# A change to a kernel

A Trainium2 kernel in Tile. Each change is traced through the code before it is run; then its result is given, and at the end why.

## The inputs

From the reference program:

~~~python
D_MODEL = 1024
BATCH = 1
SEQ = 512
DEPTH = 1
HG_WIDTH = 512
HG_HEAD_DIM = 128
HG_HEADS = HG_WIDTH // HG_HEAD_DIM
HG_CHUNK = 64
S5_WIDTH = 512
S5_GROUP = 16
S5_GROUPS = S5_WIDTH // S5_GROUP
S5_STATE = 64
DT_MIN = 1e-3
DT_MAX = 1e-1
D_FF = 2816
CONV_WIDTH = 3
PLE_DIM = 256
N_BRANCH = 2
N_IN = 4 * HG_WIDTH + S5_WIDTH + N_BRANCH * D_MODEL
SPLITS = (HG_WIDTH, 2 * HG_WIDTH, 3 * HG_WIDTH, 4 * HG_WIDTH,
          4 * HG_WIDTH + S5_WIDTH, 4 * HG_WIDTH + S5_WIDTH + D_MODEL)
EPS = 1e-6
kernel_name = "hybrid_hgrn2_s5_gated_block"
_first_inputs = setup_inputs
_narrow_inputs = setup_inputs
~~~

The reference program's inputs, by name, type and shape:

~~~text
x: float32 [1, 512, 1024]
p: float32 [1, 1, 512, 256]
norm_mix_g: float32 [1, 1024]
w_in: float32 [1, 1024, 4608]
hg_lb_logits: float32 [2, 512]
hg_norm_g: float32 [1, 128]
s5_lambda_re: float32 [1, 32, 64]
s5_lambda_im: float32 [1, 32, 64]
s5_log_dt: float32 [1, 32]
s5_b_re: float32 [1, 32, 64, 16]
s5_b_im: float32 [1, 32, 64, 16]
s5_c_re: float32 [1, 32, 16, 64]
s5_c_im: float32 [1, 32, 16, 64]
s5_d: float32 [1, 512]
s5_glu_w: float32 [1, 512, 512]
s5_glu_b: float32 [1, 512]
w_branch_hg: float32 [1, 512, 1024]
w_branch_s5: float32 [1, 512, 1024]
w_out: float32 [1, 1024, 1024]
norm_ffn_g: float32 [1, 1024]
w_up: float32 [1, 1024, 5632]
conv_w: float32 [1, 3, 5632]
conv_b: float32 [1, 5632]
w_down: float32 [1, 2816, 1024]
norm_ple_g: float32 [1, 1024]
w_ple_gate: float32 [1, 1024, 1024]
w_ple_proj: float32 [1, 256, 1024]
norm_final_g: float32 [1024]
~~~

## The kernel

This version passes the check below. Parts that the changes do not touch are left out, as marked.

~~~python
import math
from contextlib import ExitStack
import concourse.bass as bass
import concourse.tile as tile
from concourse import mybir
from concourse._compat import with_exitstack
F32 = mybir.dt.float32
F32R = mybir.dt.float32r
I32 = mybir.dt.int32
AF = mybir.ActivationFunctionType
ALU = mybir.AluOpType
PSUM = bass.MemoryType.PSUM
DRAM = bass.MemoryType.DRAM
P = 128
T = 512
D = 1024
KD = D // P
FF = 2816
NJ = FF // P
HEADS = 4
CH = 64
NCH = T // CH
L = 8
NC5 = T // L
GP = 16
CW = 1024
EPS = 1e-6
LOOK = 2
NWARM = 9
WAIT = {
# ... lines 31 to 40 left out
ORDER = "h0 v h1 g0 h2 g1 g2 h3 g3 g4 g5 g6 g7".split()
TWO_PI = 2.0 * math.pi
# ... lines 43 to 45 left out
MAGIC = 12582912.0
O_F, O_Q, O_I, O_OG, O_U, O_GH, O_GS = 512, 0, 1024, 1536, 2048, 2560, 3584
def weight_plan():
    plan = []
    add = lambda *parts: plan.append(list(parts))
# ... lines 51 to 81 left out
    for k0 in range(0, KD, 2):
        for c in (0, 512):
            add(("w_ple_gate", k0, 2, [(c, 512)]))
    return plan
def chunk_size(parts):
    return sum(nk * sum(w for _, w in cols) for _, _, nk, cols in parts)
SMALL = [("hg_g", 1), ("lb", 8), ("lr", GP), ("li", GP), ("ldt", GP), ("glu_b", 4),
         ("g_ffn", 8), ("conv_w", 3 * 2 * NJ), ("conv_b", 2 * NJ), ("g_ple", 8), ("ident", P)]
OFF = {}
# ... lines 91 to 94 left out
NSMALL = _o
@with_exitstack
def hybrid_kernel(ctx: ExitStack, tc: tile.TileContext, a):
    nc = tc.nc
    V, S, G, E = nc.vector, nc.scalar, nc.gpsimd, nc.tensor
    def bc(ap, *shape):
        return ap.to_broadcast(list(shape))
    ctx.enter_context(tc.manual_schedule(engines={mybir.EngineType.PE}))
    cp = ctx.enter_context(tc.tile_pool(name="consts", bufs=1))
    wp = ctx.enter_context(tc.tile_pool(name="wstream", bufs=1))
    ap_ = ctx.enter_context(tc.tile_pool(name="acts", bufs=1))
    psm = ctx.enter_context(tc.tile_pool(name="psmain", bufs=4, space=PSUM))
    pss = ctx.enter_context(tc.tile_pool(name="pssmall", bufs=4, space=PSUM))
    dp = ctx.enter_context(tc.tile_pool(name="scratch", bufs=1, space=DRAM))
    def main_ps(name):
        return psm.tile([P, 512], F32, tag="main", name=name)
    def small_ps(name):
        return pss.tile([P, 512], F32, tag="small", name=name)
    sm = cp.tile([P, NSMALL], F32, name="sm")
    gmix = cp.tile([P, KD], F32, name="gmix")
    ident = sm[:, OFF["ident"]:OFF["ident"] + P]
    ones = cp.tile([P, P], F32, name="ones")
    epsb = cp.tile([P, 1], F32, name="epsb")
    epsb2 = cp.tile([P, 1], F32, name="epsb2")
    def small(name, j=0, w=1):
        return sm[:, OFF[name] + j: OFF[name] + j + w]
    clock = [0.0]
    sides = []
    def tick():
        for sd in list(sides):
            if sd[0] <= clock[0]:
                d = next(sd[1], None)
                if d is None:
                    sides.remove(sd)
                else:
                    sd[0] = clock[0] + d
    def side(gen, delay=0.0):
        sides.append([clock[0] + delay, gen])
        return sides[-1]
    def finish(sd):
        if sd in sides:
            for _ in sd[1]:
                pass
            sides.remove(sd)
    def mm(out, w, x, start=True, stop=True, **kw):
        E.matmul(out, w, x, start=start, stop=stop, **kw)
        clock[0] += max(w.shape[-1], x.shape[-1]) * 1.7e-3
    plan = weight_plan()
    n_stream = len(plan) - 8
    wstate = {"next": 0, "off": 0, "ready": []}
    split_w_ = {}
    def split_w(i):
        split_w_.pop(i)()
    early = {}
    def w_chunk(i, off):
        n = chunk_size(plan[i])
        return a["W"][off: off + P * n].rearrange("(p n) -> p n", p=P)
    def load_early(i, t):
        early[i] = t
        nc.sync.dma_start(early[i], w_chunk(i, P * sum(chunk_size(p) for p in plan[:i])))
    def emit_w(dst=None):
        i = wstate["next"]
        n = chunk_size(plan[i])
        off = wstate["off"]
        wst = early.pop(i, None)
        if wst is None:
            wst = wp.tile([P, CW], F32, tag="wst", bufs=2, name=f"wst{i}")
            nc.sync.dma_start(wst[:, :n], w_chunk(i, off))
        if dst:
            whi, wlo = dst
        else:
            whi = wp.tile([P, CW], F32R, tag="whi", bufs=LOOK + 1, name=f"whi{i}")
            wlo = wp.tile([P, CW], F32R, tag="wlo", bufs=LOOK + 1, name=f"wlo{i}")
        def do():
            split(whi[:, :n], wlo[:, :n], wst[:, :n])
        if i < 3:
            split_w_[i] = do
        else:
            with tc.high_priority():
                do()
        wstate["off"] += P * n
        wstate["next"] += 1
        return whi, wlo
    def prefetch_w():
        while len(wstate["ready"]) < LOOK + 1 and wstate["next"] < n_stream:
            wstate["ready"].append(emit_w())
    def get_w():
        prefetch_w()
        return wstate["ready"].pop(0)
    def mm3(out, w, x, start, stop):
        (wh, wl), (xh, xl) = w, x
        E.matmul(out, wh, xh, start=start, stop=False)
        E.matmul(out, wh, xl, start=False, stop=False)
        E.matmul(out, wl, xh, start=False, stop=stop)
        clock[0] += 0.65
        tick()
    def cols(w, kk, width, c0, n=P):
        return tuple(t[:, kk * width + c0: kk * width + c0 + n] for t in w)
    def split(hi, lo, src):
        S.activation(hi, src, AF.Copy)
        V.tensor_tensor(out=lo, in0=src, in1=hi.bitcast(F32), op=ALU.subtract)
    def act_pair(name):
        return (ap_.tile([P, KD, T], F32R, tag="ahi", name=name + "h"),
                ap_.tile([P, KD, T], F32R, tag="alo", name=name + "l"))
    def rows(x, k):
        return tuple(t[:, k, :] for t in x)
    big = tc.alloc_tile_pool(name="big", bufs=8)
    def bigt(name):
        return big.tile([P, 2, T], F32, tag="big", name=name)
    yp = tc.alloc_tile_pool(name="yhg", bufs=1, side="right")
    hp = tc.alloc_tile_pool(name="hg", bufs=1, side="right")
    sp = tc.alloc_tile_pool(name="s5", bufs=1)
    ph = hp.tile([P, CH + T], F32, name="ph")
    hmask, smask = ph[:, 0:CH].bitcast(I32), ph[:, CH:CH + T]
    s5p = sp.tile([P, 4 * GP * 16 + 20], F32, name="s5p")
    bcp = s5p[:, 0:1024].rearrange("p (i g q) -> p i g q", i=4, g=GP)
    d16, e16 = s5p[:, 1024:1028], s5p[:, 1028:1044]
    scT = [hp.tile([P, 4, P], F32, name=f"scT{i}") for i in range(2)]
    Bbr = sp.tile([P, GP, 32], F32, name="Bbr")
    Bbi = sp.tile([P, GP, 32], F32, name="Bbi")
    st = sp.tile([P, 2, 4, 2, NC5], F32, name="st")
    zk = sp.tile([P, 4, 112], F32, tag="Hr", name="zk")
# ... lines 217 to 219 left out
    with tc.manual_schedule():
# ... lines 221 to 223 left out
        def load_x(k0, nk):
            if nk == 1:
                nc.sync.dma_start(xs[k0], a["xT"][:, k0])
            else:
                nc.sync.dma_start(xs2[k0 // 2], a["xT"][:, k0:k0 + 2])
# ... lines 229 to 242 left out
        load_early(5, wp.tile([P, CW], F32, tag="wst", bufs=2, name="wst5"))
# ... lines 244 to 247 left out
        nc.sync.dma_start(ph, a["ph"])
        for t in (*scT, zk, st, Bbr, Bbi):
            G.memset(t, 0.0)
        warm = small_ps("warm")
        for _ in range(NWARM):
            E.matmul(warm[:, 0:P], ones, ones, start=True, stop=True)
        def split_x(k):
            xk, gk = xs[k], gmix[:, k:k + 1]
            S.activation(xg[0][:, k], xk, AF.Copy, scale=gk)
            V.scalar_tensor_tensor(out=xg[1][:, k], in0=xk, scalar=gk, in1=xg[0][:, k].bitcast(F32),
                                   op0=ALU.mult, op1=ALU.subtract)
        ss1 = cp.tile([P, 48], F32, name="ss1")[:, 0:4]
        def square_x(t):
            S.activation(xt[t], xt[t], AF.Square, accum_out=ss1[:, t:t + 1])
# ... lines 262 to 273 left out
    R1 = cp.tile([P, T], F32, name="R1")
    def rstd(r, ss, pool=None, tmp=None):
        n = r.shape[-1]
        v, y = tmp or [pool.tile([P, n], F32, tag=f"rs{i}", name=f"rs{i}") for i in range(2)]
        V.tensor_scalar(out=v, in0=ss, scalar1=1.0 / D, scalar2=EPS, op0=ALU.mult, op1=ALU.add)
        V.tensor_scalar(out=y.bitcast(I32), in0=v.bitcast(I32), scalar1=1, scalar2=None,
                        op0=ALU.logical_shift_right)
        V.tensor_scalar(out=r.bitcast(I32), in0=y.bitcast(I32), scalar1=-1, scalar2=0x5F3759DF,
                        op0=ALU.mult, op1=ALU.add)
        V.tensor_scalar_mul(v, v, 0.5)
        for _ in range(3):
            V.tensor_tensor(out=y, in0=r, in1=r, op=ALU.mult)
            V.tensor_tensor(out=y, in0=y, in1=v, op=ALU.mult)
            V.scalar_tensor_tensor(out=r, in0=y, scalar=1.5, in1=r, op0=ALU.subtract, op1=ALU.mult, reverse0=True)
    def token_rstd(r, sq, pool):
        ps = small_ps("psq")
        for t in range(4):
            mm(ps[:, t * 2:t * 2 + 2], sq[:, t * P:(t + 1) * P], ones[:, 0:2])
        rstd(r, ps[:, 0:8].rearrange("p (t i) -> p t i", i=2)[:, :, 0], pool)
    def bcast_tokens(R, r, pool):
        ps = small_ps("psR")
        for t in range(4):
            dg = pool.tile([P, P], F32, tag="dg", bufs=4, name="dg")
            V.tensor_scalar_mul(dg, ident, r[:, t:t + 1])
            mm(ps[:, t * P:(t + 1) * P], ones, dg)
        V.tensor_copy(R, ps)
    def dram_ap(t, off, dims):
        base = t[:]
        return bass.AP(base.tensor, base.offset + off, dims)
    yhg = tuple(yp.tile([P, 4, T], F32R, name=f"yhg{i}", align_bytes=512) for i in "hl")
    vt = [hp.tile([P, 512], F32, name=f"vt{t}") for t in range(4)]
    d_u = dp.tile([4, 16, 8, L * NC5], F32, name="d_u")
    d_k = dp.tile([4, 16, 8, 15 * 16], F32, name="d_k")
    d_y = dp.tile([4, 16, 8, L * NC5], F32, name="d_y")
    onesr = cp.tile([P, P], F32R, name="onesr")
    V.tensor_copy(onesr, ones)
    rr1 = cp.tile([P, 4], F32, name="rr1")
    def k_outer(name, out4, x, then=None):
        ps = [main_ps(f"{name}{m}") for m in range(4)]
        k = 0
# ... lines 314 to 324 left out
    def phase_u():
        u2 = []
        def done(m, ps):
            if m % 2 == 0:
                u2.append(bigt(f"uT{m}"))
            u = u2[-1][:, m % 2]
            V.tensor_tensor(out=u.rearrange("p (s c) -> p c s", s=L),
                            in0=ps.rearrange("p (c s) -> p c s", s=L),
                            in1=R1.rearrange("p (c s) -> p c s", s=L), op=ALU.mult)
            G.dma_start(d_u[m].rearrange("q g c -> g q c"), u)
        def r1_side():
            with tc.high_priority():
                rstd(rr1, ss1, cp)
            yield WAIT["r"][1]
            with tc.high_priority():
                bcast_tokens(R1, rr1, hp)
        r1 = side(r1_side(), WAIT["r"][0])
        def then():
            head_ps["f0"] = proj("pf0", small_ps)
            finish(r1)
        k_outer("psu", done, xg, then)
    def phase_v():
        ps = [main_ps(f"psv{t}") for t in range(4)]
        for k0 in range(0, KD, 2):
            w = get_w()
            for kk in range(2):
                k = k0 + kk
                for t in range(4):
                    mm3(ps[t], tuple(x[:, k, t * P:(t + 1) * P] for x in xg), cols(w, kk, 512, 0, 512),
                        k == 0, k == KD - 1)
        for t in range(4):
            S.activation(vt[t], ps[t], AF.Copy, scale=rr1[:, t:t + 1])
    lbt = hp.tile([P, 4], F32, name="lbt")
    olb = hp.tile([P, 4], F32, name="olb")
    def hg_setup():
        e = hp.tile([P, 2, 4], F32, name="lbe")
        mx = hp.tile([P, 4], F32, name="lbm")
        lb = small("lb", 0, 8).rearrange("p (r h) -> p r h", r=2)
        V.tensor_tensor(out=mx, in0=lb[:, 0], in1=lb[:, 1], op=ALU.max)
        V.tensor_tensor(out=e, in0=lb, in1=bc(mx.unsqueeze(1), P, 2, 4), op=ALU.subtract)
        S.activation(e, e, AF.Exp)
        V.tensor_tensor(out=mx, in0=e[:, 0], in1=e[:, 1], op=ALU.add)
        V.reciprocal(mx, mx)
        V.tensor_tensor(out=lbt, in0=e[:, 0], in1=mx, op=ALU.mult)
        V.tensor_scalar(out=olb, in0=lbt, scalar1=-1.0, scalar2=1.0, op0=ALU.mult, op1=ALU.add)
    def proj(name, pool=main_ps):
        w = get_w()
        ps = pool(name)
        for k in range(KD):
            mm3(ps, cols(w, k, P, 0), rows(xg, k), k == 0, k == KD - 1)
        return ps
    def hgt(tag, h, bufs=1, dt=F32):
        return hp.tile([P, T], dt, tag=tag, bufs=bufs, name=f"{tag}{h}")
    def ch(t):
        return t.rearrange("p (c i) -> p c i", i=CH)
    def pr(t):
        return t.rearrange("p (c r i) -> p c r i", i=CH, r=2)
    head_in, head_ps = {}, {}
    def head(h):
        res = []
        for nm in ("f", "q", "og"):
            ps = head_ps.pop(f"{nm}{h}", None) or proj(f"p{nm}{h}", main_ps if h else small_ps)
            t = hgt(nm, h, 2)
            V.tensor_tensor(out=t, in0=ps, in1=R1, op=ALU.mult)
            res.append(t)
        head_in[h] = res
    def hg_side(h):
        f, q, og = head_in[h]
        S.activation(f, f, AF.Sigmoid)
        sq = hgt("e2", h)
        S.activation(sq, q, AF.Sigmoid)
        so_ = hgt("e1", h)
        S.activation(so_, og, AF.Sigmoid)
        V.tensor_scalar(out=f, in0=f, scalar1=olb[:, h:h + 1], scalar2=lbt[:, h:h + 1],
                        op0=ALU.mult, op1=ALU.add)
        kk = hgt("kk", h)
        V.tensor_scalar(out=kk, in0=f, scalar1=-1.0, scalar2=1.0, op0=ALU.mult, op1=ALU.add)
        G.tensor_tensor(out=q, in0=q, in1=sq, op=ALU.mult)
        G.tensor_tensor(out=og, in0=og, in1=so_, op=ALU.mult)
        S.activation(f, f, AF.Ln)
        b = hgt("b", h)
        V.tensor_tensor_scan(out=b, data0=smask, data1=f, initial=0.0, op0=ALU.mult, op1=ALU.add)
        e1 = hgt("e1", h)
        e2 = hgt("e2", h)
        V.tensor_tensor(out=ch(e2), in0=ch(b), in1=bc(ch(b)[:, :, CH // 2:CH // 2 + 1], P, NCH, CH),
                        op=ALU.subtract)
        V.tensor_tensor(out=ch(f), in0=bc(ch(b)[:, :, CH - 1:CH], P, NCH, CH), in1=ch(b), op=ALU.subtract)
        S.activation(f, f, AF.Exp)
        S.activation(b, b, AF.Exp)
        S.activation(e1, e2, AF.Exp)
        S.activation(e2, e2, AF.Exp, scale=-1.0)
        kc = f
        V.tensor_tensor(out=kc, in0=f, in1=kk, op=ALU.mult)
        V.tensor_tensor(out=e2, in0=e2, in1=kk, op=ALU.mult)
        G.tensor_tensor(out=e1, in0=e1, in1=q, op=ALU.mult)
        V.tensor_tensor(out=q, in0=q, in1=b, op=ALU.mult)
        qa, ka, qb = e1, e2, q
        dec = ch(b)[:, :, CH - 1]
        d2 = hp.tile([P, 4], F32, tag="d2", name=f"d2_{h}")
        V.tensor_tensor(out=d2, in0=pr(b)[:, :, 0, CH - 1], in1=pr(b)[:, :, 1, CH - 1], op=ALU.mult)
        yield WAIT["hg"][h][0]
        psc = small_ps("psc")
        sc = scT[h % 2]
        HC = CH // 2
        for t in range(4):
            c0 = t * P
            mm(psc[0:CH, c0 + CH:c0 + P], kc[:, c0:c0 + CH], qb[:, c0 + CH:c0 + P])
            for n, x0 in ((CH, HC), (HC, 0)):
                for o in (CH, 0):
                    mm(psc[o:o + n, c0 + o + x0:c0 + o + x0 + HC], ka[:, c0 + o:c0 + o + n],
                       qa[:, c0 + o + x0:c0 + o + x0 + HC])
        V.tensor_tensor(out=pr(kc)[:, :, 0], in0=pr(kc)[:, :, 0],
                        in1=bc(pr(b)[:, :, 1, CH - 1:CH], P, 4, CH), op=ALU.mult)
        V.tensor_tensor(out=pr(qb)[:, :, 1], in0=pr(qb)[:, :, 1],
                        in1=bc(pr(b)[:, :, 0, CH - 1:CH], P, 4, CH), op=ALU.mult)
        ps4 = psc.rearrange("p (t c) -> p t c", t=4)
        S.activation(sc[0:CH, :, CH:P], ps4[0:CH, :, CH:P], AF.Copy)
        for r in range(2):
            for n, c0 in ((CH, HC), (HC, 0)):
                o = r * CH
                rr, cc = slice(o, o + n), slice(o + c0, o + c0 + HC)
                V.copy_predicated(sc[rr, :, cc], bc(hmask[rr, c0:c0 + HC].unsqueeze(1), n, 4, HC), ps4[rr, :, cc])
        yield WAIT["hg"][h][1]
        pk = small_ps("pk")
        for t in range(3):
            E.transpose(pk[:, t * P:(t + 1) * P], kc[:, t * P:(t + 1) * P], ident)
            clock[0] += 0.11
        kcT = hgt("b", h)
        S.activation(kcT[:, 0:3 * P], pk[:, 0:3 * P], AF.Copy)
        yield WAIT["hg"][h][2]
        while "v" not in head_in:
            yield 0.5
        pu = small_ps("pu")
        for t in range(3):
            mm(pu[:, t * P:(t + 1) * P], kcT[:, t * P:(t + 1) * P], vt[t][:, h * P:(h + 1) * P])
        St = hp.tile([P, 3, P], F32, tag="St", name=f"St{h}")
        V.tensor_copy(St[:, 0], pu[:, 0:P])
# ... lines 462 to 466 left out
        for t in range(4):
            sl = slice(t * P, (t + 1) * P)
            mm(pso[:, sl], vt[t][:, h * P:(h + 1) * P], sc[:, t], start=True, stop=(t == 0))
            if t:
                mm(pso[:, sl], St[:, t - 1], qb[:, sl], start=False, stop=True)
        osq = hgt("kk", h)
        S.activation(osq, pso, AF.Square)
        osh = hgt("e1", h, dt=F32R)
        osl = hgt("e2", h, dt=F32R)
        G.tensor_scalar(out=osh, in0=osq, scalar1=1.0, scalar2=0.0, op0=ALU.mult, op1=ALU.add)
        G.tensor_tensor(out=osl, in0=osq, in1=osh.bitcast(F32), op=ALU.subtract)
        yield WAIT["hg"][h][4]
        pms = small_ps("pms")
        E.matmul(pms, onesr, osh, start=True, stop=False)
        E.matmul(pms, onesr, osl, start=False, stop=True)
        clock[0] += 0.43
        rs = hgt("b", h)
        S.activation(rs, pms, AF.Ln, scale=1.0 / P, bias=epsb)
        S.activation(rs, rs, AF.Exp, scale=-0.5)
        V.scalar_tensor_tensor(out=og, in0=og, scalar=small("hg_g"), in1=rs, op0=ALU.mult, op1=ALU.mult)
        V.tensor_tensor(out=og, in0=og, in1=pso, op=ALU.mult)
        split(yhg[0][:, h], yhg[1][:, h], og)
    def t16(name, n=1):
        return sp.tile([P, GP, n] if n > 1 else [P, GP], F32, name=name)
    def cmul(eng, ore, oim, are, aim, bre, bim, t1, t2):
        eng.tensor_tensor(out=t1, in0=are, in1=bre, op=ALU.mult)
        eng.tensor_tensor(out=t2, in0=aim, in1=bim, op=ALU.mult)
        eng.tensor_tensor(out=ore, in0=t1, in1=t2, op=ALU.subtract)
        eng.tensor_tensor(out=t1, in0=are, in1=bim, op=ALU.mult)
        eng.tensor_tensor(out=t2, in0=aim, in1=bre, op=ALU.mult)
        eng.tensor_tensor(out=oim, in0=t1, in1=t2, op=ALU.add)
    Ar = t16("Ar", 9)
    Ai = t16("Ai", 9)
    Wr = t16("Wr", NC5 + 1)
    Wi = t16("Wi", NC5 + 1)
    mag8 = t16("mag8")
    br_ = t16("bbr", 16)
    bi_ = t16("bbi", 16)
    tv = [sp.tile([P, 576], F32, name=f"tv{i}") for i in range(2)]
    bigs = {}
    def tmp2(*shape):
        n = math.prod(shape)
        names = "abc"[:len(shape)]
        pat = f"p ({' '.join(names)}) -> p {' '.join(names)}"
        return [t[:, :n].rearrange(pat, **dict(zip(names, shape))) for t in tv]
    def s5_setup():
        lr, li, ldt = small("lr", 0, GP), small("li", 0, GP), small("ldt", 0, GP)
# ... lines 514 to 517 left out
        V.tensor_tensor(out=ld, in0=lr, in1=dt, op=ALU.mult)
        mag = t16("mag")
        S.activation(mag, ld, AF.Exp)
        S.activation(mag8, ld, AF.Exp, scale=8.0)
        ang = sp.tile([P, 2, 2, GP], F32, name="ang")
        tmp = sp.tile([P, GP], F32, name="angt")
        def reduce(dst, src):
            V.tensor_scalar(out=tmp, in0=src, scalar1=1.0 / TWO_PI, scalar2=MAGIC, op0=ALU.mult, op1=ALU.add)
            V.tensor_scalar_add(tmp, tmp, -MAGIC)
            V.scalar_tensor_tensor(out=dst, in0=tmp, scalar=-RC1, in1=src, op0=ALU.mult, op1=ALU.add)
            V.scalar_tensor_tensor(out=dst, in0=tmp, scalar=-RC2, in1=dst, op0=ALU.mult, op1=ALU.add)
            V.scalar_tensor_tensor(out=dst, in0=tmp, scalar=-RC3, in1=dst, op0=ALU.mult, op1=ALU.add)
            V.tensor_scalar(out=dst, in0=dst, scalar1=3.141592, scalar2=-3.141592, op0=ALU.min, op1=ALU.max)
        th = t16("th")
        V.tensor_tensor(out=th, in0=li, in1=dt, op=ALU.mult)
# ... lines 533 to 535 left out
        hs, hc, h2 = (sp.tile([P, 2, GP], F32, name=n) for n in ("hs", "hc", "h2"))
        V.tensor_scalar_mul(ang[:, 1], ang[:, 0], 0.5)
        V.tensor_tensor(out=h2, in0=ang[:, 1], in1=ang[:, 1], op=ALU.mult)
        V.tensor_scalar(out=hs, in0=h2, scalar1=1.0 / 6227020800.0, scalar2=-1.0 / 39916800.0,
                        op0=ALU.mult, op1=ALU.add)
        V.tensor_tensor(out=hs, in0=hs, in1=h2, op=ALU.mult)
        for n in (9, 7, 5, 3):
            V.scalar_tensor_tensor(out=hs, in0=hs, scalar=(-1.0) ** ((n - 1) // 2) / math.factorial(n), in1=h2,
                                   op0=ALU.add, op1=ALU.mult)
        V.scalar_tensor_tensor(out=hs, in0=hs, scalar=1.0, in1=ang[:, 1], op0=ALU.add, op1=ALU.mult)
        V.tensor_scalar(out=hc, in0=h2, scalar1=1.0 / 479001600.0, scalar2=-1.0 / 3628800.0,
                        op0=ALU.mult, op1=ALU.add)
        V.tensor_tensor(out=hc, in0=hc, in1=h2, op=ALU.mult)
# ... lines 549 to 551 left out
        V.tensor_scalar_add(hc, hc, 1.0)
        sn, cs = ang[:, 0], ang[:, 1]
        V.scalar_tensor_tensor(out=sn, in0=hs, scalar=2.0, in1=hc, op0=ALU.mult, op1=ALU.mult)
        V.scalar_tensor_tensor(out=cs, in0=hs, scalar=-2.0, in1=hs, op0=ALU.mult, op1=ALU.mult)
        V.tensor_scalar_add(cs, cs, 1.0)
        V.memset(Ar[:, :, 8:9], 1.0)
        V.memset(Ai[:, :, 8:9], 0.0)
        V.tensor_tensor(out=Ar[:, :, 7], in0=mag, in1=cs[:, 0], op=ALU.mult)
        V.tensor_tensor(out=Ai[:, :, 7], in0=mag, in1=sn[:, 0], op=ALU.mult)
        for n in (1, 2, 4):
            t1, t2 = tmp2(GP, n)
            lo, hi = slice(8 - 2 * n, 8 - n), slice(8 - n, 8)
            cmul(V, Ar[:, :, lo], Ai[:, :, lo], Ar[:, :, hi], Ai[:, :, hi],
                 bc(Ar[:, :, 8 - n:9 - n], P, GP, n), bc(Ai[:, :, 8 - n:9 - n], P, GP, n), t1, t2)
        am1, nr, ni, den, tq = t16("am1"), t16("nr"), t16("ni"), t16("den"), t16("tq")
        V.tensor_scalar_add(am1, Ar[:, :, 7], -1.0)
        V.tensor_tensor(out=den, in0=lr, in1=lr, op=ALU.mult)
        V.tensor_tensor(out=tq, in0=li, in1=li, op=ALU.mult)
        V.tensor_tensor(out=den, in0=den, in1=tq, op=ALU.add)
        V.reciprocal(den, den)
        V.tensor_tensor(out=nr, in0=am1, in1=lr, op=ALU.mult)
        V.tensor_tensor(out=tq, in0=Ai[:, :, 7], in1=li, op=ALU.mult)
        V.tensor_tensor(out=nr, in0=nr, in1=tq, op=ALU.add)
        V.tensor_tensor(out=ni, in0=Ai[:, :, 7], in1=lr, op=ALU.mult)
        V.tensor_tensor(out=tq, in0=am1, in1=li, op=ALU.mult)
        V.tensor_tensor(out=ni, in0=ni, in1=tq, op=ALU.subtract)
        V.tensor_tensor(out=nr, in0=nr, in1=den, op=ALU.mult)
        V.tensor_tensor(out=ni, in0=ni, in1=den, op=ALU.mult)
        t1, t2 = tmp2(GP, 16)
        cmul(V, br_, bi_, bc(nr.unsqueeze(2), P, GP, 16), bc(ni.unsqueeze(2), P, GP, 16), bcp[:, 0], bcp[:, 1],
             t1, t2)
        for dst, src in ((Bbr, br_), (Bbi, bi_)):
            V.tensor_copy(dst[0:64, :, 0:16], src[0:64])
            V.tensor_copy(dst[64:128, :, 16:32], src[64:128])
        V.memset(Wr[:, :, 0:1], 1.0)
        V.memset(Wi[:, :, 0:1], 0.0)
        V.tensor_copy(Wr[:, :, 1], cs[:, 1])
        V.tensor_copy(Wi[:, :, 1], sn[:, 1])
        for n in (1, 2, 4, 8, 16, 32):
            t1, t2 = tmp2(GP, n)
            lo, hi = slice(1, n + 1), slice(n + 1, 2 * n + 1)
            cmul(V, Wr[:, :, hi], Wi[:, :, hi], Wr[:, :, lo], Wi[:, :, lo],
                 bc(Wr[:, :, n:n + 1], P, GP, n), bc(Wi[:, :, n:n + 1], P, GP, n), t1, t2)
    Fb = {}
    def lifted(d, b):
        return dram_ap(d, b * P * T, [[NC5, L], [T, P], [1, NC5]])
    def s5_load(b):
        uy = bigt(f"uy{b}").rearrange("p i (g c) -> p i g c", c=NC5)
        bigs[b] = uy[:, 0], bigt(f"T{b}").rearrange("p i (g c) -> p (i g) c", c=P), uy[:, 1]
        G.dma_start(uy[:, 0], lifted(d_u, b))
    def s5_tables(b):
        gs = slice(b * 4, b * 4 + 4)
        Fr = sp.tile([P, 4, 9, 16], F32, tag="Fr", name=f"Fr{b}")
        Fi = sp.tile([P, 4, 9, 16], F32, tag="Fi", name=f"Fi{b}")
        sh = (P, 4, 9, 16)
        cr = bc(bcp[:, 2, gs].unsqueeze(2), *sh)
        ci = bc(bcp[:, 3, gs].unsqueeze(2), *sh)
        ar = bc(Ar[:, gs].unsqueeze(3), *sh)
        ai = bc(Ai[:, gs].unsqueeze(3), *sh)
        t1, t2 = tmp2(4, 9, 16)
        V.tensor_tensor(out=t1, in0=cr, in1=ar, op=ALU.mult)
        G.tensor_tensor(out=t2, in0=ci, in1=ai, op=ALU.mult)
        V.tensor_tensor(out=Fr, in0=t1, in1=t2, op=ALU.subtract)
        V.tensor_tensor(out=t1, in0=cr, in1=ai, op=ALU.mult)
        G.tensor_tensor(out=t2, in0=ci, in1=ar, op=ALU.mult)
        V.scalar_tensor_tensor(out=Fi, in0=t1, scalar=-1.0, in1=t2, op0=ALU.mult, op1=ALU.subtract)
        Hr = sp.tile([P, 4, 8, 16], F32, tag="Hr", name=f"Hr{b}")
        Hi = sp.tile([P, 4, 8, 16], F32, tag="Hi", name=f"Hi{b}")
        sh = (P, 4, 8, 16)
        ar = bc(Ar[:, gs, 1:9].unsqueeze(3), *sh)
        ai = bc(Ai[:, gs, 1:9].unsqueeze(3), *sh)
        br = bc(br_[:, gs].unsqueeze(2), *sh)
        bi = bc(bi_[:, gs].unsqueeze(2), *sh)
        t1, t2 = tmp2(4, 8, 16)
        V.tensor_tensor(out=t1, in0=ar, in1=br, op=ALU.mult)
        G.tensor_tensor(out=t2, in0=ai, in1=bi, op=ALU.mult)
        V.tensor_tensor(out=Hr, in0=t1, in1=t2, op=ALU.subtract)
        V.tensor_tensor(out=t1, in0=ar, in1=bi, op=ALU.mult)
        G.tensor_tensor(out=t2, in0=ai, in1=br, op=ALU.mult)
        V.tensor_tensor(out=Hi, in0=t1, in1=t2, op=ALU.add)
        yield WAIT["s5"][b][0]
        pk = small_ps("ps5k")
        for i in range(4):
            E.matmul(pk[i * 32:(i + 1) * 32, 0:P], Bbr[:, b * 4 + i],
                     Fr[:, i, 1:9].rearrange("p t q -> p (t q)"), start=True, stop=False)
        for i in range(4):
            E.matmul(pk[i * 32:(i + 1) * 32, 0:P], Bbi[:, b * 4 + i],
                     Fi[:, i, 1:9].rearrange("p t q -> p (t q)"), start=False, stop=True)
        clock[0] += 0.6
        kt = sp.tile([P, 8, 16], F32, tag="kt", name=f"kt{b}")
        S.activation(kt, pk[:, 0:P].rearrange("p (t q) -> p t q", t=8), AF.Copy)
        V.scalar_tensor_tensor(out=kt[:, 7], in0=e16, scalar=d16[:, b:b + 1], in1=kt[:, 7],
                               op0=ALU.mult, op1=ALU.add)
        G.dma_start(d_k[b].rearrange("p g t -> g p t")[:, :, 0:128], kt.rearrange("p t q -> p (t q)"))
        G.dma_start(bigs[b][1], dram_ap(d_k, b * 16 * 8 * 240, [[16, 8], [240, P], [1, P]]))
        yield WAIT["s5"][b][1]
        et = sp.tile([P, 2, 4, P], F32, tag="et", name=f"et{b}")
        for ri, h_ in enumerate((Hr, Hi)):
            pt = small_ps("ps5t")
            for i in range(4):
                E.transpose(pt[:, i * P:(i + 1) * P], h_[:, i].rearrange("p s q -> p (s q)"), ident)
            S.activation(et[:, ri], pt.rearrange("p (g n) -> p g n", g=4), AF.Copy)
        Fb[b] = (Fr, Fi, et)
        yield WAIT["s5"][b][2]
    def s5_states(b):
        Fr, Fi, et = Fb[b]
        gs = slice(b * 4, b * 4 + 4)
        pv = small_ps("ps5v")
        for ri in range(2):
            for i in range(4):
                for r in range(2):
                    g = (b * 4 + i) * 2 + r
                    mm(pv[r * 64:(r + 1) * 64, (ri * 4 + i) * NC5:(ri * 4 + i + 1) * NC5],
                             et[:, ri, i, r * 64:(r + 1) * 64], bigs[b][0][:, i * 2 + r], start=True, stop=True)
        v = pv.rearrange("p (r g c) -> p r g c", r=2, g=4)
        z = sp.tile([P, 2, 4, NC5], F32, tag="Hr", name=f"z{b}")
        cf = sp.tile([P, 4, NC5], F32, tag="kt", name=f"cf{b}")
        G.memset(cf[:, :, 0:1], 0.0)
        V.tensor_copy(cf[:, :, 1:], bc(mag8[:, gs].unsqueeze(2), P, 4, NC5 - 1))
        t1, t2 = tmp2(4, NC5)
        wr, wi = Wr[:, gs, 0:NC5], Wi[:, gs, 0:NC5]
        V.tensor_tensor(out=t1, in0=v[:, 0], in1=wr, op=ALU.mult)
        V.tensor_tensor(out=t2, in0=v[:, 1], in1=wi, op=ALU.mult)
        V.tensor_tensor(out=z[:, 0], in0=t1, in1=t2, op=ALU.add)
        V.tensor_tensor(out=t1, in0=v[:, 1], in1=wr, op=ALU.mult)
        V.tensor_tensor(out=t2, in0=v[:, 0], in1=wi, op=ALU.mult)
        V.tensor_tensor(out=z[:, 1], in0=t1, in1=t2, op=ALU.subtract)
        for ri in range(2):
            zz = z[:, ri].rearrange("p g c -> p (g c)")
            V.tensor_tensor_scan(out=zz, data0=cf.rearrange("p g c -> p (g c)"), data1=zz, initial=0.0,
                                 op0=ALU.mult, op1=ALU.add)
        n = NC5 - 1
        t1, t2 = t1[:, :, :n], t2[:, :, :n]
        zr, zi, wr, wi = z[:, 0, :, :n], z[:, 1, :, :n], wr[:, :, :n], wi[:, :, :n]
        for ri, (x, y, op) in enumerate(((zr, zi, ALU.subtract), (zi, zr, ALU.add))):
            V.tensor_tensor(out=t1, in0=x, in1=wr, op=ALU.mult)
            V.tensor_tensor(out=t2, in0=y, in1=wi, op=ALU.mult)
            for r in range(2):
                rr = slice(r * 64, (r + 1) * 64)
                V.tensor_tensor(out=st[rr, ri, :, r, 1:], in0=t1[rr], in1=t2[rr], op=op)
        yield WAIT["s5"][b][3]
        py = small_ps("ps5y")
        for i in range(4):
            gp = b * 4 + i
            o = py[:, i * P:(i + 1) * P]
            mm(o, Fr[:, i, 0:8].rearrange("p t q -> p (t q)"), st[:, 0, i].rearrange("p r c -> p (r c)"),
                     start=True, stop=False)
            for r in range(2):
                g = gp * 2 + r
                mm(o[:, r * NC5:(r + 1) * NC5], bigs[b][1][:, i * 2 + r], bigs[b][0][:, i * 2 + r], start=False, stop=False,
                         skip_group_check=True)
            mm(o, Fi[:, i, 0:8].rearrange("p t q -> p (t q)"), st[:, 1, i].rearrange("p r c -> p (r c)"),
                     start=False, stop=True)
        yl = bigs[b][2]
        S.activation(yl, py.rearrange("p (g c) -> p g c", g=8), AF.Copy)
        G.dma_start(lifted(d_y, b), yl)
    s5x = {}
    def s5_out():
        gp = s5x["pool"] = tc.alloc_tile_pool(name="gates", bufs=1, reuse_waits="tile")
        gf, gh, gl, oh, ol = [gp.tile([P, 4, T], dt, name=n) for n, dt in
                              (("gf", F32), ("gh", F32R), ("gl", F32R), ("s5oh", F32R), ("s5ol", F32R))]
        for m in range(4):
            yT = gp.tile([P, T], F32, tag="sg", bufs=2, name=f"yT{m}")
            G.dma_start(yT, d_y[m].rearrange("q g c -> g q c"))
            S.activation(gf[:, m].rearrange("p (c s) -> p s c", s=L)[:, ::-1, :],
                         yT.rearrange("p (s c) -> p s c", s=L), AF.Gelu_apprx_tanh)
            split(gh[:, m], gl[:, m], gf[:, m])
        s5x["g"], s5x["o"] = (gf, gh, gl), (oh, ol)
    s5_done = [0]
    def s5_side():
        for b in range(4):
            yield from s5_tables(b)
            yield from s5_states(b)
            s5_done[0] += 1
            yield WAIT["s5"][b][4]
        sp.release()
        s5_out()
    def s5_glu():
        (gf, gh, gl), s5o = s5x["g"], s5x["o"]
        w = get_w(), get_w()
        for m in range(4):
            ps = main_ps(f"psg{m}")
            for k in range(4):
                mm3(ps, cols(w[k // 2], k % 2, 512, m * P), rows((gh, gl), k), k == 0, k == 3)
            sg = s5x["pool"].tile([P, T], F32, tag="sg", bufs=2, name=f"sg{m}")
            S.activation(sg, ps, AF.Sigmoid, bias=small("glu_b", m))
            V.tensor_tensor(out=sg, in0=sg, in1=gf[:, m], op=ALU.mult)
            split(s5o[0][:, m], s5o[1][:, m], sg)
    sig = {}
    def gate(m):
# ... lines 742 to 747 left out
        if m < 2:
            sig[m] = yp.tile([P, 2, T], F32, name=f"sig{m}")
# ... lines 750 to 755 left out
        S.activation(sig[m], sig[m], AF.Sigmoid)
    def hg_all():
        for h in range(HEADS):
            while h not in head_in:
                yield 0.5
            yield from hg_side(h)
    phase_u()
    hg_setup()
    with tc.high_priority():
        s5_setup()
    for b in range(4):
        s5_load(b)
    hg = side(hg_all())
    for n in ORDER:
        if n == "v":
            phase_v()
            head_in["v"] = vt
        elif n[0] == "h":
            head(int(n[1]))
# ... lines 775 to 783 left out
    mp = tc.alloc_tile_pool(name="merged", bufs=1, side="right", reuse_waits="tile")
    merged = tuple(mp.tile([P, KD, T], F32R, name=f"mg{i}", align_bytes=512) for i in "hl")
    for m in range(KD):
# ... lines 787 to 792 left out
        V.tensor_tensor(out=a_, in0=a_, in1=ps[0], op=ALU.mult)
        V.tensor_tensor(out=b_, in0=b_, in1=ps[1], op=ALU.mult)
        V.tensor_tensor(out=a_, in0=a_, in1=b_, op=ALU.add)
        split(merged[0][:, m], merged[1][:, m], a_)
    s5x["pool"].release()
    big.release()
    xp = tc.alloc_tile_pool(name="resid", bufs=1, reuse_waits="tile")
    xr = xp.tile([P, KD, T], F32, name="xr")
    for k0 in range(0, KD, 2):
        nc.sync.dma_start(xr[:, k0:k0 + 2], a["xT"][:, k0:k0 + 2])
    Rt = xp.tile([P, T], F32, name="R2")
    sqs = xp.tile([P, T], F32, name="sqs")
    def finish_x(m, ps, x, g):
        xm = xr[:, m]
        V.tensor_tensor(out=xm, in0=xm, in1=ps, op=ALU.add)
        S.activation(x[0][:, m], xm, AF.Copy, scale=small(g, m))
        V.scalar_tensor_tensor(out=x[1][:, m], in0=xm, scalar=small(g, m), in1=x[0][:, m].bitcast(F32),
                               op0=ALU.mult, op1=ALU.subtract)
        if m == 0:
            S.activation(sqs, xm, AF.Square)
        else:
            sq = xp.tile([P, T], F32, tag="sq", bufs=2, name=f"sq{m}")
            S.activation(sq, xm, AF.Square)
            G.tensor_tensor(out=sqs, in0=sqs, in1=sq, op=ALU.add)
    def r2_sums():
        h, l = (fp.tile([P, T + 2], F32R, tag="u", bufs=3, name=n)[:, 0:T] for n in ("sqh", "sql"))
        split(h, l, sqs)
        yield
        ps = small_ps("psR2")
        E.matmul(ps, onesr, h, start=True, stop=False)
        E.matmul(ps, onesr, l, start=False, stop=True)
        rstd(Rt, ps, tmp=[fp.tile([P, T], F32, tag="c", bufs=3, name=f"rs{i}") for i in range(2)])
    x1 = act_pair("x1g")
    def w_out_done(m, ps):
        finish_x(m, ps, x1, "g_ffn")
# ... lines 828 to 836 left out
    gpool = tc.alloc_tile_pool(name="ffn_g", bufs=1, reuse_waits="tile")
    gs_ = [(gpool.tile([P, T], F32R, name=f"gh{j}"), gpool.tile([P, T], F32R, name=f"gl{j}")) for j in range(NJ)]
    fp = tc.alloc_tile_pool(name="ffn", bufs=1, reuse_waits="tile")
    def up_done(j, ps):
        c = []
        for i in range(2):
            jj = i * NJ + j
            u = fp.tile([P, T + 2], F32, tag="u", bufs=3, name=f"u{j}_{i}")
            G.memset(u[:, 0:2], 0.0)
            V.tensor_tensor(out=u[:, 2:], in0=ps[i], in1=Rt, op=ALU.mult)
            t = fp.tile([P, T], F32, tag="c", bufs=3, name=f"c{j}_{i}")
# ... lines 848 to 853 left out
        V.tensor_tensor(out=c[0], in0=c[0], in1=c[1], op=ALU.mult)
# ... lines 855 to 876 left out
    lp = tc.alloc_tile_pool(name="x2tok", bufs=1, side="right", reuse_waits="tile")
    x2tok = lp.tile([P, 4, D], F32, name="x2tok")
    def to_tokens(m):
        ps = small_ps(f"ptk{m}")
        for t in range(4):
            E.transpose(ps[:, t * P:(t + 1) * P], xr[:, m, t * P:(t + 1) * P], ident)
            clock[0] += 0.11
        S.activation(x2tok[:, :, m * P:(m + 1) * P], ps.rearrange("p (t c) -> p t c", t=4), AF.Copy)
    def tok_side(ms):
        for m in ms:
            to_tokens(m)
            yield 0.0
# ... lines 889 to 903 left out
    pp = tc.alloc_tile_pool(name="ple", bufs=1, reuse_waits="tile")
    pe = pp.tile([P, 4, D], F32, name="pe")
    gfin = pp.tile([P, D], F32, name="gfin")
    nc.sync.dma_start(gfin, a["gfin"])
    wple = [(pp.tile([P, CW], F32R, name=f"wgh{i}"), pp.tile([P, CW], F32R, name=f"wgl{i}")) for i in range(8)]
    for i in range(8):
        emit_w(wple[i])
    def p_proj(t, c, w, lo=0, n=512):
        ps = main_ps(f"ppe{t}{c}{lo}")
        for k in range(2):
            mm3(ps[:, 0:n], cols(pT, k, T, t * P), cols(w, k, 512, lo, n), k == 0, k == 1)
        return ps[:, 0:n]
# ... lines 916 to 920 left out
    r3 = xp.tile([P, 112], F32, name="r3")[:, 0:4]
    token_rstd(r3, sqs, xp)
    def ple_gate(t, c, ps):
        y = pp.tile([P, T], F32, tag="y", bufs=4, name=f"y{t}{c}")
        S.activation(y, ps, AF.Sigmoid, scale=r3[:, t:t + 1])
        return y
    def ple_mix(t, y, p, c0, n, ss):
        sl = slice(c0, c0 + n)
        V.tensor_tensor(out=y, in0=y, in1=p, op=ALU.mult)
        V.tensor_tensor(out=y, in0=y, in1=x2tok[:, t, sl], op=ALU.add)
        S.activation(pe[:, t, sl], y, AF.Square, accum_out=ss)
        V.tensor_tensor(out=y, in0=y, in1=gfin[:, sl], op=ALU.mult)
    def ple_out(t, ys, ss, bias):
        r = pp.tile([P, 1], F32, tag="r", bufs=2, name=f"r{t}")
        S.activation(r, ss, AF.Sqrt, scale=1.0 / D, bias=bias)
        V.reciprocal(r, r)
        S.activation(ys[0], ys[0], AF.Copy, scale=r)
        V.tensor_scalar_mul(ys[1], ys[1], r)
        nc.scalar.dma_start(a["out"][t][:, 512:1024], ys[1])
        nc.sync.dma_start(a["out"][t][:, 0:512], ys[0])
# ... lines 941 to 947 left out
    def gate_ps(t, c):
        pc = small_ps(f"pgb{t}{c}")
        for k in range(KD):
            mm3(pc, tuple(x[:, k, t * P:(t + 1) * P] for x in x2),
                cols(wple[k // 2 * 2 + c], k % 2, 512, 0, 512), k == 0, k == KD - 1)
        return pc
    for t in range(3):
        ss = pp.tile([P, 3], F32, tag="ss", bufs=2, name=f"ss{t}")
# ... lines 956 to 959 left out
        V.tensor_tensor(out=ss[:, 0:1], in0=ss[:, 0:1], in1=ss[:, 1:2], op=ALU.add)
        ple_out(t, ys, ss[:, 0:1], epsb)
    ss = pp.tile([P, 3], F32, tag="ss", bufs=2, name="ss3")
    y0 = ple_gate(3, 0, gate_ps(3, 0))
    ple_mix(3, y0, p_proj(3, 0, wpa), 0, 512, ss[:, 0:1])
    with tc.manual_schedule():
# ... lines 966 to 974 left out
        V.tensor_tensor(out=ss[:, 0:1], in0=ss[:, 0:1], in1=ss[:, 1:2], op=ALU.add)
        V.tensor_scalar(out=ss[:, 0:1], in0=ss[:, 0:1], scalar1=1.0 / D, scalar2=EPS, op0=ALU.mult, op1=ALU.add)
        yg = pp.tile([P, T], F32, tag="y", bufs=4, name="yg")
        V.tensor_tensor(out=yg, in0=y1, in1=gfin[:, 512:1024], op=ALU.mult)
# ... lines 979 to 982 left out
def _layout(i):
# ... lines 984 to 992 left out
        for name, k0, nk, cs in parts:
# ... lines 994 to 1015 left out
    s5p = np.concatenate([s5bc.reshape(P, -1), f["s5_d"][0].reshape(4, P).T,
                          np.tile(np.eye(16, dtype=np.float32), (8, 1))], axis=1)
    return {
# ... lines 1019 to 1021 left out
        "gfin": np.tile(f["norm_final_g"][None, :], (P, 1)),
    }
def build(arrays):
    import concourse.bacc as bacc
    nc = bacc.Bacc("TRN2", target_bir_lowering=False, num_devices=1)
    args = {n: nc.dram_tensor(n, v.shape, mybir.dt.from_np(v.dtype), kind="ExternalInput").ap()
            for n, v in arrays.items()}
    args["out"] = nc.dram_tensor("out", (4, P, D), F32, kind="ExternalOutput").ap()
    with tile.TileContext(nc) as tc:
        hybrid_kernel(tc, args)
    return nc
def kernel(**inputs):
    import numpy as np
    from concourse.bass_utils import run_bass_kernel_spmd
    arrays = {n: np.ascontiguousarray(v) for n, v in _layout(inputs).items()}
    nc = build(arrays)
    r = run_bass_kernel_spmd(nc, [arrays], core_ids=[0])
    return np.asarray(r.results[0]["out"]).reshape(1, T, D)
~~~

## The check

Each version is built for the chip and then run in the instruction-level simulator with its race detector on. The run must end, and the outputs must be finite and agree with the reference within bounds. A version can fail by a data race, a semaphore race, a deadlock, NaN or inf, wrong values, a read of memory that it has not written, or a refusal by the build. The simulator fills memory that was never written with NaN and refuses most reads of bytes that still belong to an earlier tile. Tile gives a tile its slot at its first write; tiles of one tag take their slots in the order in which the code first writes them, while other ready work may be reordered; a deadlock over slots is found when the kernel is built.

## Change 1, to the kernel above

~~~diff
--- before.py
+++ after.py
@@ -145,7 +145,7 @@
     split_w_ = {}
     def split_w(i):
         split_w_.pop(i)()
-    early = {}
+    early, lo_ins = {}, {}
     def w_chunk(i, off):
         n = chunk_size(plan[i])
         return a["W"][off: off + P * n].rearrange("(p n) -> p n", p=P)
@@ -166,7 +166,7 @@
             whi = wp.tile([P, CW], F32R, tag="whi", bufs=LOOK + 1, name=f"whi{i}")
             wlo = wp.tile([P, CW], F32R, tag="wlo", bufs=LOOK + 1, name=f"wlo{i}")
         def do():
-            split(whi[:, :n], wlo[:, :n], wst[:, :n])
+            lo_ins[i] = split(whi[:, :n], wlo[:, :n], wst[:, :n]).ins
         if i < 3:
             split_w_[i] = do
         else:
@@ -192,7 +192,7 @@
         return tuple(t[:, kk * width + c0: kk * width + c0 + n] for t in w)
     def split(hi, lo, src):
         S.activation(hi, src, AF.Copy)
-        V.tensor_tensor(out=lo, in0=src, in1=hi.bitcast(F32), op=ALU.subtract)
+        return V.tensor_tensor(out=lo, in0=src, in1=hi.bitcast(F32), op=ALU.subtract)
     def act_pair(name):
         return (ap_.tile([P, KD, T], F32R, tag="ahi", name=name + "h"),
                 ap_.tile([P, KD, T], F32R, tag="alo", name=name + "l"))
@@ -395,12 +395,11 @@
         S.activation(sq, q, AF.Sigmoid)
         so_ = hgt("e1", h)
         S.activation(so_, og, AF.Sigmoid)
-        V.tensor_scalar(out=f, in0=f, scalar1=olb[:, h:h + 1], scalar2=lbt[:, h:h + 1],
-                        op0=ALU.mult, op1=ALU.add)
+        S.activation(f, f, AF.Identity, scale=olb[:, h:h + 1], bias=lbt[:, h:h + 1])
         kk = hgt("kk", h)
         V.tensor_scalar(out=kk, in0=f, scalar1=-1.0, scalar2=1.0, op0=ALU.mult, op1=ALU.add)
-        G.tensor_tensor(out=q, in0=q, in1=sq, op=ALU.mult)
-        G.tensor_tensor(out=og, in0=og, in1=so_, op=ALU.mult)
+        V.tensor_tensor(out=q, in0=q, in1=sq, op=ALU.mult)
+        V.tensor_tensor(out=og, in0=og, in1=so_, op=ALU.mult)
         S.activation(f, f, AF.Ln)
         b = hgt("b", h)
         V.tensor_tensor_scan(out=b, data0=smask, data1=f, initial=0.0, op0=ALU.mult, op1=ALU.add)
@@ -416,7 +415,7 @@
         kc = f
         V.tensor_tensor(out=kc, in0=f, in1=kk, op=ALU.mult)
         V.tensor_tensor(out=e2, in0=e2, in1=kk, op=ALU.mult)
-        G.tensor_tensor(out=e1, in0=e1, in1=q, op=ALU.mult)
+        V.tensor_tensor(out=e1, in0=e1, in1=q, op=ALU.mult)
         V.tensor_tensor(out=q, in0=q, in1=b, op=ALU.mult)
         qa, ka, qb = e1, e2, q
         dec = ch(b)[:, :, CH - 1]
@@ -428,11 +427,10 @@
         HC = CH // 2
         for t in range(4):
             c0 = t * P
+            for o in range(0, P, HC):
+                cc = slice(c0 + o, c0 + o // CH * CH + CH)
+                mm(psc[o:o + HC, cc], ka[:, c0 + o:c0 + o + HC], qa[:, cc])
             mm(psc[0:CH, c0 + CH:c0 + P], kc[:, c0:c0 + CH], qb[:, c0 + CH:c0 + P])
-            for n, x0 in ((CH, HC), (HC, 0)):
-                for o in (CH, 0):
-                    mm(psc[o:o + n, c0 + o + x0:c0 + o + x0 + HC], ka[:, c0 + o:c0 + o + n],
-                       qa[:, c0 + o + x0:c0 + o + x0 + HC])
         V.tensor_tensor(out=pr(kc)[:, :, 0], in0=pr(kc)[:, :, 0],
                         in1=bc(pr(b)[:, :, 1, CH - 1:CH], P, 4, CH), op=ALU.mult)
         V.tensor_tensor(out=pr(qb)[:, :, 1], in0=pr(qb)[:, :, 1],
@@ -473,8 +471,7 @@
         S.activation(osq, pso, AF.Square)
         osh = hgt("e1", h, dt=F32R)
         osl = hgt("e2", h, dt=F32R)
-        G.tensor_scalar(out=osh, in0=osq, scalar1=1.0, scalar2=0.0, op0=ALU.mult, op1=ALU.add)
-        G.tensor_tensor(out=osl, in0=osq, in1=osh.bitcast(F32), op=ALU.subtract)
+        split(osh, osl, osq)
         yield WAIT["hg"][h][4]
         pms = small_ps("pms")
         E.matmul(pms, onesr, osh, start=True, stop=False)
@@ -577,6 +574,11 @@
         V.tensor_tensor(out=ni, in0=ni, in1=tq, op=ALU.subtract)
         V.tensor_tensor(out=nr, in0=nr, in1=den, op=ALU.mult)
         V.tensor_tensor(out=ni, in0=ni, in1=den, op=ALU.mult)
+        def rest():
+            with tc.issue_after(lo_ins[6]):
+                s5_setup2(nr, ni, cs, sn)
+        return rest
+    def s5_setup2(nr, ni, cs, sn):
         t1, t2 = tmp2(GP, 16)
         cmul(V, br_, bi_, bc(nr.unsqueeze(2), P, GP, 16), bc(ni.unsqueeze(2), P, GP, 16), bcp[:, 0], bcp[:, 1],
              t1, t2)
@@ -610,10 +612,10 @@
         ai = bc(Ai[:, gs].unsqueeze(3), *sh)
         t1, t2 = tmp2(4, 9, 16)
         V.tensor_tensor(out=t1, in0=cr, in1=ar, op=ALU.mult)
-        G.tensor_tensor(out=t2, in0=ci, in1=ai, op=ALU.mult)
+        V.tensor_tensor(out=t2, in0=ci, in1=ai, op=ALU.mult)
         V.tensor_tensor(out=Fr, in0=t1, in1=t2, op=ALU.subtract)
         V.tensor_tensor(out=t1, in0=cr, in1=ai, op=ALU.mult)
-        G.tensor_tensor(out=t2, in0=ci, in1=ar, op=ALU.mult)
+        V.tensor_tensor(out=t2, in0=ci, in1=ar, op=ALU.mult)
         V.scalar_tensor_tensor(out=Fi, in0=t1, scalar=-1.0, in1=t2, op0=ALU.mult, op1=ALU.subtract)
         Hr = sp.tile([P, 4, 8, 16], F32, tag="Hr", name=f"Hr{b}")
         Hi = sp.tile([P, 4, 8, 16], F32, tag="Hi", name=f"Hi{b}")
@@ -624,10 +626,10 @@
         bi = bc(bi_[:, gs].unsqueeze(2), *sh)
         t1, t2 = tmp2(4, 8, 16)
         V.tensor_tensor(out=t1, in0=ar, in1=br, op=ALU.mult)
-        G.tensor_tensor(out=t2, in0=ai, in1=bi, op=ALU.mult)
+        V.tensor_tensor(out=t2, in0=ai, in1=bi, op=ALU.mult)
         V.tensor_tensor(out=Hr, in0=t1, in1=t2, op=ALU.subtract)
         V.tensor_tensor(out=t1, in0=ar, in1=bi, op=ALU.mult)
-        G.tensor_tensor(out=t2, in0=ai, in1=br, op=ALU.mult)
+        V.tensor_tensor(out=t2, in0=ai, in1=br, op=ALU.mult)
         V.tensor_tensor(out=Hi, in0=t1, in1=t2, op=ALU.add)
         yield WAIT["s5"][b][0]
         pk = small_ps("ps5k")
@@ -692,16 +694,19 @@
         yield WAIT["s5"][b][3]
         py = small_ps("ps5y")
         for i in range(4):
-            gp = b * 4 + i
             o = py[:, i * P:(i + 1) * P]
-            mm(o, Fr[:, i, 0:8].rearrange("p t q -> p (t q)"), st[:, 0, i].rearrange("p r c -> p (r c)"),
-                     start=True, stop=False)
-            for r in range(2):
-                g = gp * 2 + r
-                mm(o[:, r * NC5:(r + 1) * NC5], bigs[b][1][:, i * 2 + r], bigs[b][0][:, i * 2 + r], start=False, stop=False,
-                         skip_group_check=True)
-            mm(o, Fi[:, i, 0:8].rearrange("p t q -> p (t q)"), st[:, 1, i].rearrange("p r c -> p (r c)"),
-                     start=False, stop=True)
+            hs = [(slice(q * 64, (q + 1) * 64), slice(q * 4, (q + 1) * 4)) for q in range(2)]
+            for ri, F in ((0, Fr), (2, None), (1, Fi)):
+                for q, tq in hs:
+                    if F is not None:
+                        mm(o[q], F[:, i, tq].rearrange("p t q -> p (t q)"), st[:, ri, i].rearrange("p r c -> p (r c)"),
+                           start=ri == 0, stop=ri == 1, skip_group_check=True)
+                if F is None:
+                    for r in range(2):
+                        g = i * 2 + r
+                        for q, tq in hs:
+                            mm(o[q, r * NC5:(r + 1) * NC5], bigs[b][1][:, g, q], bigs[b][0][:, g],
+                               start=False, stop=False, skip_group_check=True)
         yl = bigs[b][2]
         S.activation(yl, py.rearrange("p (g c) -> p g c", g=8), AF.Copy)
         G.dma_start(lifted(d_y, b), yl)
@@ -762,7 +767,7 @@
     phase_u()
     hg_setup()
     with tc.high_priority():
-        s5_setup()
+        s5_setup()()
     for b in range(4):
         s5_load(b)
     hg = side(hg_all())
~~~

### Trace

1. Hunks in the diff's order.
- `early, lo_ins = {}, {}`: a new Python dict.
- `do()` stores `split(...).ins` under `lo_ins[i]`. The tiles `whi`, `wlo`, `wst` are unchanged.
- `split` returns its VectorE instruction.
- `hg_side`: the affine on `f` moves to ScalarE `AF.Identity` with [P,1] scale and bias. The products on `q`, `og` and `e1` move from GpSimd to VectorE.
- Scores: a new tiling of writes into `psc` (one PSUM bank, rows by 32), now before the cross-chunk block.
- `osh`/`osl` (tags `e1`, `e2`, F32R) are now made by `split`.
- `s5_setup` is cut in two. The second half runs under `tc.issue_after(lo_ins[6])`.
- `s5_tables`: four products move from GpSimd to VectorE (`tv` scratch).
- `s5_states`: the `py` matmuls are split into two 64-partition halves.
- The call becomes `s5_setup()()`.

2. `split` and `lo_ins`. The stored object is the VectorE subtract, so its engine is VectorE. Other callers ignore the return value. For `i < 3` the closure is deferred by `split_w_[i] = do`; for `i >= 3` `do()` runs at once, so `lo_ins[6]` exists as soon as chunk 6 is emitted. The attribute `.ins` is a builder name that the printed lines do not otherwise use, so it stays a small residual doubt.

3. Is key 6 present when `rest()` runs? `weight_plan` and `k_outer` are partly left out. A chunk must fit `[P, CW]` with CW = 1024. The u weights are 8 k-tiles of 512 columns, 4096 per partition, hence at least four chunks. `proj("pf0", small_ps)` inside `then` takes one more `get_w`, since f0 is 8 × 128 = 1024. `get_w` first fills `ready` to LOOK+1 = 3 and then pops one, so the fifth call leaves at least 5 + 2 = 7 emitted, indices 0 to 6. `phase_u()` precedes `s5_setup()()`. Provided u streams through `get_w`, as the printed callers do, the key exists, exactly at the minimum, and any finer chunking only raises the count.

4. Can the new NoSync edge close a cycle? Each VectorE instruction of `s5_setup2` is queued behind the chunk-6 subtract. That subtract needs the `wst6` load, the ScalarE copy to `whi6`, and the slots of `whi3`/`wlo3` (bufs=3). Those slots are freed by chunk 3's matmuls, and `wst6` needs the slot of `wst4` (bufs=2), freed by chunk 4's split. Chunk 3's matmuls and the side (`rstd(rr1, ...)`, `bcast_tokens`) read `xg`, `ss1` and `ident`. None reads `Wr`, `Wi`, `Bbr`, `Bbi`, `br_` or `bi_`, the outputs of `s5_setup2`. TensorE follows code order and every one of those matmuls stands before the S5 tables. Nothing here waits for `s5_setup2`, so the cycle does not form.

5. Names in `s5_setup2(nr, ni, cs, sn)`. Its body uses `tmp2`, `cmul`, `bc`, `bcp`, `br_`, `bi_`, `Bbr`, `Bbi`, `Wr` and `Wi`, all bound in `hybrid_kernel`, plus the four arguments. `cs` and `sn` are views of `ang`, written by `V.scalar_tensor_tensor(out=sn, ...)` and `out=cs` before `rest` is called. `nr` and `ni` end with their multiplication by `den`. The call sits inside the same `tc.high_priority()`. No left-out s5_setup local appears in the printed second half.

6. The ScalarE affine. The old form was f·olb + lbt. The new form is `func(scale * in + bias)` with `scale=olb`, `bias=lbt`, which is the same value. The Trainium skill's ScalarE page allows both operands as per-partition pointers, and identity is among the filler functions in every table set. `olb` and `lbt` are written in `hg_setup()`, which runs before any `hg_side`. `f` is read and written in place by one instruction, as with the sigmoid above it. Ordering against the next `kk` on VectorE comes from tile tracking.

7. Engine moves in `hg_side`. `q`, `sq`, `og`, `so_`, `e1` are all SBUF tiles starting at partition 0, so both VectorE inputs begin in one quadrant. Tags: `e2` is first written as `sq`, then as the difference tile, then as `osl`; `e1` as `so_`, then the exponential, then `osh`. That first-write order is unchanged. For `osh`, the new first writer is ScalarE, which must wait for the score matmuls that read `qa`; those stand earlier in TensorE's order. `split` copies to F32R and subtracts the bitcast, the same residual as before, and both halves feed `onesr` matmuls. No wait points back at `pms`.

8. Scores, by hand for t=0 (c0=0), HC=32, CH=64.
- o=0: rows 0:32, `cc` = 0:64.
- o=32: rows 32:64, `cc` = 32 : 0+64 = 32:64.
- o=64: rows 64:96, `cc` = 64:128.
- o=96: rows 96:128, `cc` = 64+32 : 128 = 96:128.
- Then rows 0:64, columns 64:128 from `kc`, `qb`.

For t=3, c0=384 only shifts the columns, the last being 480:512, inside the 512-word bank. Readers: `copy_predicated` takes rows o:o+64 with columns o+32:o+64, and rows o:o+32 with columns o:o+32. For r=0 these are rows 0:64 × 32:64 (from o=0 and o=32) and rows 0:32 × 0:32 (from o=0). For r=1, rows 64:128 × 96:128 and rows 64:96 × 64:96. All are written. ScalarE reads 0:64 × 64:128, also written. Does a later `start=True` in the same bank spoil an earlier block? The skill's PSUM page says first_mm clears bits over the bank × quadrants, not data, and each block is a single closed matmul. Nothing is lost. Rows starting at 96 with M=32 suit a column tile, as `pk[i*32:(i+1)*32]` already uses at i=3.

9. `kc` and `qb` are scaled in place after these matmuls. Moving the cross-chunk matmul to the end of each t still leaves it ahead of the `pr(kc)` write in code, so the tracked write-after-read holds.

10. `s5_tables`: `t1` and `t2` are distinct `tv` tiles; each t2 product precedes its consumer and all now share VectorE. Same operands, same order, no changed value.

11. `py`, i=0. Output partition is t·16+q, so half 0 (partitions 0:64) is t 0:4 and half 1 (64:128) is t 4:8. `F[:, i, tq]` gives 4×16 = 64 columns in that order. The T weight `bigs[b][1][:, g, q]` takes its columns 0:64 or 64:128, with g = i·2+r, equal to the old index; the moving operand is `bigs[b][0][:, g]` as before. Output `o[q, r*NC5:(r+1)*NC5]` is 64 × 64.

Flags: `start=ri == 0` is true only for the two Fr halves. Half 0 clears quadrants 0 and 1, half 1 clears 2 and 3, so neither clears the other's bits. The T and Fi matmuls then add in TensorE order. At i=3 the start clears bits of columns 0:384 too, but those groups have already ended and their data stays. All contractions use K=128, so no two row tiles meet in the bank. The local `hs` and `tq` shadow nothing used here.

12. The clock estimate. For each i the old code added 4 × 0.2176 = 0.87; the new adds 4 × 0.2176 + 4 × 0.1088 = 1.31. Sides may resume at a different tick. Could the `pss` pool of four jam? `pso` is held from its matmuls until `pms` is read; each side holds few banks, slots come from a free pool, and the S5 side's `small_ps` tiles are evacuated without later TensorE work. Three slots keep turning. Head loops still wait on `head_in`, and `bigs` tiles are unchanged. No blocked order follows.

13. Weighing. The riskiest new access is `lo_ins[6]`, present only because five `get_w` calls with three chunks ahead emit index 6; `while len(wstate["ready"]) < LOOK + 1` closes it. The half-split accumulation is closed by the per-quadrant clearing. Remaining doubt lies in the unseen chunk list and the changed interleaving. The forecast is that the version will pass.

Verdict before the run: it passes the check (chance of passing: 86 in 100).

### Result

The version passed the check.

## Why change 1 passed

A near version produced NaN or inf:

~~~text
NonfiniteError: psc_1675 has 23 nonfinite elements, 0.140380859375%
~~~

From that version to this one:

~~~diff
--- before.py
+++ after.py
@@ -425,9 +425,10 @@
         psc = small_ps("psc")
         sc = scT[h % 2]
+        HC = CH // 2
         for t in range(4):
             c0 = t * P
-            for o in (CH, 0):
-                cc = slice(c0 + o, c0 + o + CH)
-                mm(psc[o:o + CH, cc], ka[:, cc], qa[:, cc])
+            for o in range(0, P, HC):
+                cc = slice(c0 + o, c0 + o // CH * CH + CH)
+                mm(psc[o:o + HC, cc], ka[:, c0 + o:c0 + o + HC], qa[:, cc])
             mm(psc[0:CH, c0 + CH:c0 + P], kc[:, c0:c0 + CH], qb[:, c0 + CH:c0 + P])
         V.tensor_tensor(out=pr(kc)[:, :, 0], in0=pr(kc)[:, :, 0],
@@ -438,6 +439,8 @@
         S.activation(sc[0:CH, :, CH:P], ps4[0:CH, :, CH:P], AF.Copy)
         for r in range(2):
-            rr = slice(r * CH, (r + 1) * CH)
-            V.copy_predicated(sc[rr, :, rr], bc(hmask[rr].unsqueeze(1), CH, 4, CH), ps4[rr, :, rr])
+            for n, c0 in ((CH, HC), (HC, 0)):
+                o = r * CH
+                rr, cc = slice(o, o + n), slice(o + c0, o + c0 + HC)
+                V.copy_predicated(sc[rr, :, cc], bc(hmask[rr, c0:c0 + HC].unsqueeze(1), n, 4, HC), ps4[rr, :, cc])
         yield WAIT["hg"][h][1]
         pk = small_ps("pk")
~~~

The score matmuls could break most easily. `ka` comes from `e2` after `S.activation(e2, e2, AF.Exp, scale=-1.0)` and `qa` from the opposite sign, both measured from the chunk's element `CH // 2`. As `b` sums logarithms of the forget gate, which should be below zero, late keys make `ka` large and early queries make `qa` large. Only rows 32:64 against columns 0:32 of a chunk multiply large by large, and those entries are non-causal.

The near version computed whole 64 by 64 blocks, including that corner, and the run reported nonfinite `psc`. Its 23 elements at 0.140380859375% give 16384, which equals 64 × 4 × 64, the view `ps4[rr, :, rr]` read by the old `copy_predicated`. ScalarE's view `ps4[0:CH, :, CH:P]` has the same size, but it lies outside the corner and is the same in both versions, so the predicated read is likely the one named.

The passing change uses `cc = slice(c0 + o, c0 + o // CH * CH + CH)`: o=0 covers columns 0:64, o=32 only 32:64. The corner is neither written nor read by the split `copy_predicated`. The kernel before the change skipped it too, through `for n, x0 in ((CH, HC), (HC, 0))`. The rule comes from the code's arithmetic and the message. Whether the predicate would discard the bad values on a chip was not run.

The trace in hindsight. The forecast was right. Step 8 decided the layout: its row and column ranges recount correctly, and every element read is written. It never asked why rows 32:64 by columns 0:32 are left out, so the overflow risk stayed unexamined, and step 13 named `lo_ins[6]` as the riskiest access instead.

Step 12 is false in "held from its matmuls until `pms` is read": `pso` is last read later, by `V.tensor_tensor(out=og, in0=og, in1=pso, op=ALU.mult)`. Its "Three slots keep turning" was a guess; its clock sums recount correctly.

Steps 3 and 4 rest on left-out chunk and early-load lines; step 4's "`wst6` needs the slot of `wst4`" is not shown by the printed code, since `load_early(5, ...)` writes `wst5` ahead of its turn in that tag. The pass settles that `.ins`, key 6 and the new edge build without deadlock.

To carry over. When score blocks built from opposite-sign exponentials are retiled, check that no written and read block pairs late keys with early queries of one chunk, as well as that every element read is written.
